# A change to a kernel

A Trainium2 kernel in raw Bass. Each change is traced through the code before it is run; then its result is given, and at the end why.

## The inputs

From the reference program:

~~~python
D_MODEL = 1024
BATCH = 1
SEQ = 256
DEPTH = 2
CHUNK = 64
Q_BLOCK = 128
HEAD_DIM = 64
RMS_EPS = 1e-6
A_HEADS = 4
A_V_DIM = 2 * HEAD_DIM
B_HEADS = 8
IDX_HEADS = 4
IDX_DIM = HEAD_DIM
TOPK_MAX = 256
C_HEADS = D_MODEL // HEAD_DIM
C_LEFT_CHUNKS = 8
C_BAND = (C_LEFT_CHUNKS + 1) * CHUNK
C_REL_CLIP = 128
T5_BUCKETS = 32
T5_MAX_DIST = 1024
T5_HEADS = A_HEADS + B_HEADS
N_GROUPS = 4
EXPERTS_PER_GROUP = 8
N_EXPERTS = N_GROUPS * EXPERTS_PER_GROUP
EXPERT_TOPK = 2
D_EXPERT = D_MODEL // 2
N_EVEN = (DEPTH + 1) // 2
N_ODD = DEPTH // 2
AB_WIDTHS = (A_HEADS * 2 * HEAD_DIM, A_HEADS * 2 * HEAD_DIM, A_HEADS * A_V_DIM,
             B_HEADS * HEAD_DIM, HEAD_DIM, HEAD_DIM, IDX_HEADS * IDX_DIM, IDX_DIM, IDX_HEADS)
AB_SPLITS = tuple(sum(AB_WIDTHS[:i + 1]) for i in range(len(AB_WIDTHS) - 1))
AB_IN = sum(AB_WIDTHS)
AB_OUT = A_HEADS * A_V_DIM + B_HEADS * HEAD_DIM
NEG = -1e30
kernel_name = "hybrid_chunk_causal_diff_dsa_band_hmoe"
def setup_inputs(seed: int = 0) -> dict:
    key = jax.random.key(seed)
    ks = jax.random.split(key, 20)
    f32 = jnp.float32
    def nrm(k, shape, fan_in):
        return jax.random.normal(k, shape, f32) * (fan_in ** -0.5)
    def gain(k, shape):
        return 1.0 + 0.02 * jax.random.normal(k, shape, f32)
    return {
        "x": jax.random.normal(ks[0], (BATCH, SEQ, D_MODEL), f32),
        "t5_bias": 0.2 * jax.random.normal(ks[1], (T5_BUCKETS, T5_HEADS), f32),
        "ln_mix": gain(ks[2], (DEPTH, D_MODEL)),
        "ln_ffn": gain(ks[3], (DEPTH, D_MODEL)),
        "ln_final": gain(ks[4], (D_MODEL,)),
        "ab_w_in": nrm(ks[5], (N_EVEN, D_MODEL, AB_IN), D_MODEL),
        "ab_w_out": nrm(ks[6], (N_EVEN, AB_OUT, D_MODEL), AB_OUT),
        "diff_lambda": 0.1 * jax.random.normal(ks[7], (N_EVEN, 4, HEAD_DIM), f32),
        "diff_subln": gain(ks[8], (N_EVEN, A_V_DIM)),
        "c_w_in": nrm(ks[9], (N_ODD, D_MODEL, 3 * C_HEADS * HEAD_DIM), D_MODEL),
        "c_w_out": nrm(ks[10], (N_ODD, C_HEADS * HEAD_DIM, D_MODEL), C_HEADS * HEAD_DIM),
        "c_rel_bias": 0.2 * jax.random.normal(ks[11], (N_ODD, 2 * C_REL_CLIP + 1, C_HEADS), f32),
        "moe_w_rg": nrm(ks[12], (DEPTH, D_MODEL, N_GROUPS), D_MODEL),
        "moe_b_rg": 0.01 * jax.random.normal(ks[13], (DEPTH, N_GROUPS), f32),
        "moe_w_re": nrm(ks[14], (DEPTH, D_MODEL, N_EXPERTS), D_MODEL),
        "moe_b_re": 0.01 * jax.random.normal(ks[15], (DEPTH, N_EXPERTS), f32),
        "moe_w_gate": nrm(ks[16], (DEPTH, N_EXPERTS, D_MODEL, D_EXPERT), D_MODEL),
        "moe_w_up": nrm(ks[17], (DEPTH, N_EXPERTS, D_MODEL, D_EXPERT), D_MODEL),
        "moe_w_down": nrm(ks[18], (DEPTH, N_EXPERTS, D_EXPERT, D_MODEL), D_EXPERT),
    }
def setup_inputs(seed=0):
    import zlib
    import numpy as np
    out = dict(_drawn_inputs(seed))
    spreads = {}
    factors = {'ln_final': 2.867, 'moe_b_rg': 7.136, 'moe_b_re': 2.922}
    for name, (base, spread) in spreads.items():
        noise = np.random.default_rng([zlib.crc32(name.encode()), seed]).standard_normal(out[name].shape)
        drawn = base * np.exp(spread * noise) if base else spread * noise
        out[name] = __import__('jax').numpy.asarray(drawn.astype(out[name].dtype))
    for name, factor in factors.items():
        out[name] = (out[name] * factor).astype(out[name].dtype)
    return out
~~~

## The kernel

This version passes the check below. Parts that the changes do not touch are left out, as marked.

~~~python
from contextlib import ExitStack
import numpy as np
import concourse.bass as bass
from concourse import mybir
FP32 = mybir.dt.float32
INT32 = mybir.dt.int32
ALU = mybir.AluOpType
ACT = mybir.ActivationFunctionType
AX = mybir.AxisListType
P = 128
SEQ, D, DEPTH = 256, 1024, 2
NT = SEQ // P
NK = D // P
CHUNK = 64
EPS = 1e-6
A_HEADS, B_HEADS, C_HEADS, IDX_HEADS, HD = 4, 8, 16, 4, 64
# ... lines 17 to 19 left out
BUCKETS = 32
# ... lines 21 to 23 left out
GROUPS, PER_GROUP, TOP_EXPERTS = 4, 8, 2
EXPERTS = GROUPS * PER_GROUP
F = D // 2
NF = F // P
ROUTES = GROUPS + EXPERTS
CW = 256
# ... lines 30 to 37 left out
AT_ONCE = 2
SLOTS = P // AT_ONCE
PAIRS = EXPERTS // AT_ONCE
MAX_PASSES = SEQ // SLOTS
# ... lines 42 to 44 left out
UP_CHUNKS = 4
KPU = NK // UP_CHUNKS
CHUNKS = 2 * UP_CHUNKS + NF
BL = SEQ + P - 1
BW = BL + 1
PICKS = NT * AT_ONCE
UNITS = 16
# ... lines 52 to 57 left out
ROUND = PLACES // (PLACES - CHUNKS)
# ... lines 59 to 88 left out
def events(layer):
# ... lines 90 to 102 left out
                step += 1
    return out + [("step", n, None) for n in range(step, UNITS + FLUSH)]
# ... lines 105 to 110 stand in the diff
AREA = SLOTS * (AT_ONCE + 1)
COPIES = AT_ONCE * NT
FIRST_COPIES = 1 + NK // PER_BANK * (COPIES - 1)
# ... lines 114 to 122 left out
def build(nc, x, x_turned, gain0, t5, ln_mix, ln_ffn, ln_final, ab_in, ab_out, lam, subln, c_in, c_out, rel,
          w_rg, b_rg, w_re, b_re, w_gate, w_up, w_down, consts, hot_t5, hot_rel, out):
    ctx = ExitStack()
    with ctx:
        def sb(name, shape, dt=FP32):
            return ctx.enter_context(nc.sbuf_tensor(name, shape, dt))
        def sem(name):
            return ctx.enter_context(nc.semaphore(name))
# ... lines 131 to 137 left out
        mix = sb("mix", [P, 6144])
        gain_att = sb("gain_att", [P, D + ATT * 2 * SEQ])
        wr = sb("wr", [P, NK, ROUTES])
        br_gain = sb("br_gain", [P, DEPTH * ROUTES + 2 * DEPTH * NK])
        br = br_gain[:, 0:DEPTH * ROUTES].rearrange("p (l n) -> p l n", l=DEPTH)
        drop0 = sb("drop0", [P, P])
        sm = sb("sm", [P, 128])
        more_passes = sb("more_passes", [1, 1], INT32)
        PS = ctx.enter_context(nc.psum_tensor("PS", [P, 8, 512], FP32))
        bounce = nc.dram_tensor("bounce", [DEPTH, C_HEADS, BW], FP32, kind="Internal")
        wo = places[:, CHUNKS:PLACES, :].rearrange("p c (k n) -> p c k n", n=D)
        xn = acts[:, 0:NT * D].rearrange("p (t n) -> p t n", t=NT)
        xT = acts[:, NT * D:2 * NT * D].rearrange("p (k n) -> p k n", k=NK)
        kon = acts[:, 2 * NT * D:2 * NT * D + 3 * P + SEQ]
        sorted_x = [acts[:, NT * D:2 * NT * D], acts[:, 0:NT * D]]
        gain = gain_att[:, 0:D]
        att = gain_att[:, D:].rearrange("p (u a n) -> p u a n", u=ATT, a=2)
        ident = kon[:, 0:P]
        before = kon[:, P:2 * P]
        ones = kon[:, 2 * P:3 * P]
        def at(base, *shape):
            n = int(np.prod(shape))
            ap = mix[:, base:base + n]
            if len(shape) == 2:
                ap = ap.rearrange("p (a b) -> p a b", b=shape[1])
            if len(shape) == 3:
                ap = ap.rearrange("p (a b c) -> p a b c", b=shape[1], c=shape[2])
            return ap
# ... lines 166 to 176 left out
        junk = [at(1536, D), at(5120, D)]
        qkC = at(0, 16, SEQ)
        vC = at(4096, NT, D)
# ... lines 180 to 186 stand in the diff
        rank = at(4096, NT, EXPERTS)
        comb = at(4160, NT, EXPERTS)
        tables = at(4224, 3, MAX_PASSES * EXPERTS).bitcast(INT32)
        hid = at(4608, F)
        hidT = gain_att[:, SLOT_W:SLOT_W + F].rearrange("p (a b) -> p a b", a=NF)
        lg = at(4608, NT, ROUTES)
        prod = at(4680, NT, EXPERTS)
        rsm = at(4744, 192)
        chose_before = at(4936, NT, 2 * EXPERTS + 1)
        late, both, early = (at(5066 + 2 * j, NT) for j in range(3))
# ... lines 197 to 210 left out
        rstd = sm[:, 2:4]
        half = sm[:, 4:12]
# ... lines 213 to 220 left out
        gain_col = br_gain[:, DEPTH * ROUTES:DEPTH * ROUTES + 2 * DEPTH * NK]
        left = sm[:, 112:114]
# ... lines 223 to 228 stand in the diff
            n = once(i, c)
            if n is None:
# ... lines 231 to 247 left out
        s_known = sem("counts_copied")
        s_wrg = sem("router_gained")
        s_hturn, s_hgain = sem("h_turned"), sem("h_gained")
        s_gain, s_ss, s_ms, s_rs, s_xn = sem("gain_in"), sem("squares"), sem("mean_sq"), sem("rstd"), sem("normed")
# ... lines 252 to 257 left out
        s_tp, s_pt, s_pv, s_out = sem("p_turned"), sem("pT_ready"), sem("pv_done"), per_layer("out_read")
# ... lines 259 to 262 left out
        s_h = sem("residual")
        s_wr, s_br = per_layer("router_in"), sem("router_bias_in")
        s_lg, s_rd, s_re, s_ch, s_rk = (sem("route_logits"), sem("route_diff"), sem("route_exp"), sem("chosen"), sem("ranked"))
        s_go = per_layer("routed")
        s_used = per_layer("chunks_used")
        s_now, s_pk, s_pw = per_layer("columns_copied"), sem("picked"), per_layer("pick_weighted")
        s_wt, s_base = sem("weights_known"), sem("bases_known")
        s_g, s_xa, s_xd = sem("gathered"), sem("gathered_act"), sem("gathered_dve")
        s_xg, s_pkt, s_pkT = per_layer("xg_ready"), per_layer("pick_turned"), per_layer("pickT_ready")
        s_si, s_hi = per_layer("silu_ready"), per_layer("hidden_ready")
        s_ht, s_hT = per_layer("hid_turned"), per_layer("hidT_ready")
# ... lines 274 to 280 stand in the diff
        block = ctx.enter_context(nc.Block())
        def proj_dst(l, c):
# ... lines 283 to 287 left out
        def _(sp):
            def first_loads():
                rows = place(0).rearrange("p (k n) -> p k n", n=CW)
                for j in range(4):
                    ks = slice(2 * j, 2 * j + 2)
# ... lines 293 to 336 left out
            for l in range(DEPTH):
# ... lines 338 to 356 left out
                for c in range(CHUNKS):
                    if c < IN_CHUNKS[l]:
                        sp.wait_ge(s_proj[l], c + 1)
# ... lines 360 to 362 left out
                sp.wait_ge(s_lo, UNITS * l + UNITS)
                if l == 0:
                    sp.wait_ge(s_ssa, 3 * 4)
                for c in range(OUT_CHUNKS + 1, OUT_CHUNKS + 1 + IN_BIAS):
                    chunk(l, KEPT, KEPT, c)
                for m in range(OUT_CHUNKS):
                    sp.wait_ge(s_od[l], 3 + m + 1)
# ... lines 370 to 376 stand in the diff
                    chunk(l, 1, 1, c)
                for i in range(2, 2 * ROUND):
                    for c in range(0, CHUNKS, 2):
                        if once(i, c) is None:
                            sp.wait_ge(s_used[l], used_before(i, c + 1))
                            two_chunks(l, i, i, c)
                sp.wait_ge(s_go[l], 1)
                trips = sp.snap(sp.value_load(more_passes[0:1, 0:1], min_val=0, max_val=MAX_PASSES - 1) * PAIRS + PAIRS)
# ... lines 385 to 395 left out
        def _(pool):
# ... lines 397 to 457 left out
            for t in range(NT):
                pool.wait_ge(s_ss, 2 * DEPTH * NT + 1 + t)
                pool.tensor_scalar(ssq_eps[:, t:t + 1], ssq[:, 2 * t:2 * t + 1], EPS, None, ALU.add).then_inc(s_ms, 1)
                pool.wait_ge(s_ms, 2 * DEPTH * NT + 2 * t + 1)
                pool.wait_ge(s_ss, 2 * DEPTH * NT + 3 + t)
                pool.tensor_tensor(ssq_eps[:, t:t + 1], ssq[:, 2 * t + 1:2 * t + 2], ssq_eps[:, t:t + 1], ALU.add).then_inc(s_ms, 1)
                pool.wait_ge(s_ms, 2 * DEPTH * NT + 2 * t + 2)
# ... lines 465 to 475 stand in the diff
                act.wait_ge(s_turn, 4 * j + 2 * t + 2)
                act.activation(xT[:, 4:8, t * P:(t + 1) * P], PS[:, 2 * t + 1].rearrange("p (k n) -> p k n", k=4), ACT.Copy)\
                    .then_inc(s_ta, 1)
            def exps(l, u):
                act.wait_ge(s_lo, UNITS * l + u + 1)
# ... lines 481 to 484 left out
            def probs_copy(l, u):
                kind, _, _, n = unit_of(l, u)
# ... lines 487 to 491 left out
            def outputs(l, u):
                kind, i, qt, _ = unit_of(l, u)
# ... lines 494 to 517 left out
            def mixer(l):
                for what, n, _ in events(l):
                    if what == "copy" and l and n == 0:
                        act.wait_ge(s_proj[l], 1)
                        for t in range(NT):
                            act.wait_ge(s_rs, 2 * 2 * l + t + 1)
                            ins = act.activation(vC[:, t, 0:CW], PS[:, 6, t * CW:(t + 1) * CW], ACT.Copy, scale=rstd[:, t:t + 1])
                        ins.then_inc(s_pa[l], 1)
# ... lines 526 to 529 left out
                    elif what == "spread":
                        spread_copy()
# ... lines 532 to 539 stand in the diff
                            exps(l, n)
                        if output_due(n) and unit_of(l, n - FLUSH)[0] == "a":
# ... lines 542 to 544 left out
            act.dma_start(gain_col, gain0).then_inc(s_gcol, 16)
# ... lines 546 to 559 left out
            act.activation(rstd_rows, PS[:, 0, 0:SEQ], ACT.Copy).then_inc(s_rbs, 1)
            act.wait_ge(s_vec, 2)
            act.activation(rows_rel, PS[0:C_HEADS, 5, 0:BW], ACT.Copy).then_inc(s_vecsb, 1)
            act.wait_ge(s_lred, 2)
# ... lines 564 to 571 stand in the diff
                        act.activation(xT[:, 2:4, t * P:(t + 1) * P], PS[:, 2 * t + 1, 0:2 * P].rearrange("p (k n) -> p k n", k=2),
                                       ACT.Copy).then_inc(s_ta, 1)
                def counts_copy(t):
                    act.wait_ge(s_rk, 2 * NT * l + 2 * t + 2)
                    act.activation(known[:, t], PS[:, 5, t * P:t * P + 2 * EXPERTS + 1], ACT.Copy).then_inc(s_known, 1)
# ... lines 577 to 580 left out
                for t in range(NT):
                    act.wait_ge(s_h, 4 * l + 2 * t + 2)
                    squares(2 * l + 1, t, mix[:, (4 + t) * D:(5 + t) * D])
# ... lines 584 to 596 stand in the diff
                    return [entry_of(i, e, j) for j in range(3)]
                def ranges(entries, ready, blocks=slice(0, NK), first_of_all=False):
                    for e in range(AT_ONCE):
                        first, to, second = entries[e]
                        for t, start, at_col in ((0, first, e * SLOTS), (1, second, to + e * SLOTS)):
                            src = acts[:, bass.ds(start + (NT * D if t == 0 else 0), NK * SEQ)].rearrange("p (b n) -> p b n", b=NK)
                            dst = mix[:, bass.ds(at_col, NK * AREA)].rearrange("p (b n) -> p b n", b=NK)
                            if not (first_of_all and e == t == 0):
                                act.wait_ge(s_xg[l], ready + 2 * e + t)
                            act.activation(dst[:, blocks, 0:SLOTS], src[:, blocks, 0:SLOTS], ACT.Copy).then_inc(s_xg[l], 1)
                def first_ranges(to0, first1, to1, second1):
                    def dst(at_col, ks):
                        return mix[:, bass.ds(at_col, NK * AREA)].rearrange("p (b n) -> p b n", b=NK)[:, ks, 0:SLOTS]
                    def sorted0(start, ks):
                        return acts[:, bass.ds(start + NT * D, NK * SEQ)].rearrange("p (b n) -> p b n", b=NK)[:, ks, 0:SLOTS]
                    act.wait_ge(s_xa, NK // PER_BANK * (l + 1))
                    act.activation(xg[:, :, 0:SLOTS], sorted_x[0].rearrange("p (b n) -> p b n", b=NK)[:, :, 0:SLOTS], ACT.Copy)\
                        .then_inc(s_xg[l], 1)
                    for b in range(NK // PER_BANK):
                        ks = slice(b * PER_BANK, (b + 1) * PER_BANK)
# ... lines 617 to 649 stand in the diff
                act.wait_ge(s_base, 3 * l + 2)
                to0, first1 = entry_of(0, 0, 1), entry_of(0, 1, 0)
                for b in range(NK // PER_BANK):
# ... lines 653 to 655 left out
                counts_copy(1)
                act.wait_ge(s_base, 3 * l + 3)
# ... lines 658 to 670 stand in the diff
                with act.Fori(0, trips - (ROUND + LAST)) as i:
                    experts(i + ROUND)
# ... lines 673 to 682 left out
            for n, (t, b) in enumerate(((0, 1), (1, 0))):
                cols = slice(512 * b, 512 * b + 512)
                act.wait_ge(s_hgain, 4 + n + 1)
                act.wait_ge(s_rs, 2 * 2 * DEPTH + t + 1)
                act.activation(xn[:, t, cols], xn[:, t, cols], ACT.Copy, scale=rstd[:, t:t + 1]).then_inc(s_xua, 1)
            act.wait_ge(s_xua, NK // 2 + 2)
            act.dma_start(out[0, P:2 * P, 0:512], xn[:, 1, 0:512]).then_inc(s_final, 16)
        @block.vector
        def _(dve):
            chain = [0]
            def link(ins):
                chain[0] += 1
                ins.then_inc(s_dve, 1)
# ... lines 696 to 702 stand in the diff
                dve.wait_ge(s_turn, 4 * j + 2 * t + 1)
                dve.tensor_copy(xT[:, 0:4, t * P:(t + 1) * P], PS[:, 2 * t].rearrange("p (k n) -> p k n", k=4)).then_inc(s_td, 1)
# ... lines 705 to 795 left out
            def residual(l, q):
                t, n = q // 2, q % 2
# ... lines 798 to 816 stand in the diff
                return group[:, t].unsqueeze(2).broadcast_to((P, GROUPS, PER_GROUP))
# ... lines 818 to 827 stand in the diff
                link(dve.tensor_tensor_scan(upg[:, t], group[:, t], group[:, t], 0.0, ALU.add, ALU.max))
                link(dve.scalar_tensor_tensor(group[:, t], upg[:, t], 1.0, group[:, t], ALU.is_le, ALU.mult))
# ... lines 830 to 843 left out
            def weights(l, t, known=None):
# ... lines 845 to 855 left out
                ins = dve.tensor_tensor(ge(comb[:, t]), by_expert(t), ee.unsqueeze(1).broadcast_to((P, GROUPS, PER_GROUP)), ALU.mult)
                if known is None:
                    link(ins)
                else:
                    ins.then_inc(known, 1)
            def picks(l, t):
# ... lines 862 to 866 left out
                iota = kon[:, 3 * P:3 * P + SEQ]
                link(dve.tensor_scalar(pick[:, t], iota, late[:, t:t + 1], None, ALU.is_equal))
                dve.scalar_tensor_tensor(pick[:, t], iota, early[:, t:t + 1], pick[:, t], ALU.is_equal, ALU.add).then_inc(s_pk, 1)
# ... lines 870 to 876 stand in the diff
                    link(dve.tensor_scalar(tables[0:1, 1, cols], part, float(SLOTS), None, ALU.min))
                    link(dve.tensor_scalar(part, known[0:1, 0, 0:EXPERTS], -1.0, float(SLOTS * j), ALU.mult, ALU.add))
                    link(dve.scalar_tensor_tensor(part, part, 0.0, known[0:1, 1, EXPERTS:2 * EXPERTS], ALU.max, ALU.add))
                    link(dve.tensor_scalar(tables[0:1, 2, cols], part, float(SEQ), None, ALU.min))
            def ranks(l):
                dve.wait_ge(s_known, NT * (l + 1))
# ... lines 883 to 891 left out
            def passes(l):
                link(dve.tensor_tensor(total, known[:, 0, 0:EXPERTS], known[:, 1, 0:EXPERTS], ALU.add))
                link(dve.tensor_reduce(mxc, total, AX.X, ALU.max))
                for j in range(1, MAX_PASSES):
                    link(dve.tensor_scalar(stp[:, j:j + 1], mxc, float(SLOTS * j), None, ALU.is_gt))
                link(dve.tensor_reduce(stp[:, 0:1], stp[:, 1:MAX_PASSES], AX.X, ALU.add))
                later_entries()
                dve.tensor_copy(more_passes[:, :], stp[0:1, 0:1]).then_inc(s_go[l], 1)
# ... lines 900 to 906 stand in the diff
                dve.wait_ge(s_xt[k // 2], 16)
                dve.tensor_scalar(x_gained[:, k], x_raw[:, k], gain_col[:, k:k + 1], None, ALU.mult).then_inc(s_xud, 1)
            dve.wait_ge(s_kon, 16)
            for t in range(NT):
                dve.wait_ge(s_rs, t + 1)
                dve.tensor_scalar(rstd_diag[:, t], ident, rstd[:, t:t + 1], None, ALU.mult).then_inc(s_dg, 1)
            def scale_x():
                dve.wait_ge(s_xua, NK // 2)
                for half in range(2):
                    ks = slice(half * NK // 2, (half + 1) * NK // 2)
# ... lines 917 to 929 left out
            for l in range(DEPTH):
                if l:
# ... lines 932 to 936 left out
                    for half in range(2):
                        ks = slice(half * NK // 2, (half + 1) * NK // 2)
# ... lines 939 to 941 left out
                if l == 0:
                    for t in range(NT):
                        dve.wait_ge(s_turn, 2 * t + 1)
                        dve.tensor_copy(xT[:, 0:2, t * P:(t + 1) * P], PS[:, 2 * t, 0:2 * P].rearrange("p (k n) -> p k n", k=2))\
                            .then_inc(s_td, 1)
                residual(l, 0)
# ... lines 948 to 980 stand in the diff
                trips = dve.snap(more * PAIRS + PAIRS)
# ... lines 982 to 988 stand in the diff
                    dve.wait_ge(s_sca[l], n + 1)
                    dve.tensor_tensor(h[:, t, cols], PS[:, Y_BANK[q]], h[:, t, cols], ALU.add).then_inc(s_add[l], 1)
# ... lines 991 to 1000 left out
                summed(3)
                if l + 1 < DEPTH:
# ... lines 1003 to 1009 stand in the diff
                scaled(2 * DEPTH, t, slice(512 * t, 512 * t + 512))
        @block.tensor
        def _(pe):
            mm = nc.tensor.matmul
# ... lines 1014 to 1028 left out
            def project_tile(l, pos, quarter):
                half, ks = quarter // 2, range(quarter % 2 * NK // 2, (quarter % 2 + 1) * NK // 2)
# ... lines 1031 to 1154 left out
            def out_part(l, q, part, signal=False):
                t, b = q // 2, q % 2
                for m in part:
                    k = m if q == 3 else OUT_ORDER[l][m]
                    if q == 0:
                        pe.wait_ge(s_place[l][CHUNKS + k // KPC], 16)
                    if l:
                        src = qkC[:, k]
                    else:
                        src = qB[:, k - 4] if k >= 4 else xT[:, k]
                    last = mm(PS[:, OUT_BANK[q]], src[:, t * P:(t + 1) * P], wo[:, k // KPC, k % KPC, 512 * b:512 * b + 512],
                              start=(m == 0), stop=(m == NK - 1))
                    if q == 3 and m % KPC == KPC - 1:
                        last.then_inc(s_od[l], 1)
                    elif m == NK - 1:
                        last.then_inc(s_od[l], 1)
# ... lines 1171 to 1209 left out
            def route(l, t, ks=range(NK)):
                if t == 0:
                    pe.wait_ge(s_wrg, l + 1)
                for k in ks:
                    if k == 0:
# ... lines 1215 to 1234 stand in the diff
                        pe.wait_ge(s_known, NT * (l + 1))
                    for kk in range(PER_BANK):
# ... lines 1237 to 1239 left out
            def experts(l):
# ... lines 1241 to 1245 left out
                def up_chunk(i, first, n, rounds, c):
                    part = c // UP_CHUNKS
                    if first and c == 0:
                        pe.wait_ge(s_xa, NK // PER_BANK * (l + 1))
                    if first and 0 < c < NK // PER_BANK - 1:
                        gather(l, 1, [c + 1])
                    if first and c < UP_CHUNKS:
                        pe.wait_ge(s_xg[l], 3 * c + 4)
                    if not first and c == 0:
                        pe.wait_ge(s_xg[l], i * COPIES + FIRST_COPIES)
                    if not first and c == UP_CHUNKS:
                        pe.wait_ge(s_pkT[l], i)
                    chunk_there(n, c, rounds)
                    w = [slot(n, c, e).rearrange("p (k n) -> p k n", k=KPU) for e in range(AT_ONCE)]
                    for kk in range(KPU):
                        k = c % UP_CHUNKS * KPU + kk
                        for e in range(AT_ONCE):
                            last = mm(PS[e * SLOTS:(e + 1) * SLOTS, 2 + part, :], xg[:, k, e * SLOTS:(e + 1) * SLOTS],
                                      w[e][:, kk, :], start=(k == 0), stop=(k == NK - 1))
                    last.then_inc(s_used[l], 1)
                def down_chunk(n, rounds, k):
                    chunk_there(n, 2 * UP_CHUNKS + k, rounds)
                    w = [slot(n, 2 * UP_CHUNKS + k, e) for e in range(AT_ONCE)]
                    for b in range(2):
                        for e in range(AT_ONCE):
                            last = mm(PS[e * SLOTS:(e + 1) * SLOTS, 6 + b, :], hidT[:, k, e * SLOTS:(e + 1) * SLOTS],
                                      w[e][:, 512 * b:512 * b + 512], start=(k == 0), stop=(k == NF - 1))
                    last.then_inc(s_used[l], 1)
                def scatter(q, first=False, final=False):
                    t, b = q // 2, q % 2
                    last = mm(PS[:, Y_BANK[q]], pickT[:, t], ye[:, 512 * b:512 * b + 512], start=first, stop=final)
                    if final:
                        last.then_inc(s_sca[l], 1)
                def ye_there(i):
                    pe.wait_ge(s_ya[l], i + 1)
                    pe.wait_ge(s_yd[l], i + 1)
                    pe.wait_ge(s_pkT[l], i + 1)
                def last_pair(i, n, rounds):
                    for c in range(2 * UP_CHUNKS):
                        up_chunk(i, False, n, rounds, c)
                        if c == 1:
                            ye_there(i - 1)
# ... lines 1288 to 1305 stand in the diff
                                chunk_there(n, 2 * UP_CHUNKS + k, rounds)
                            for e in range(AT_ONCE):
                                last = mm(PS[e * SLOTS:(e + 1) * SLOTS, 6 + b, :], hidT[:, k, e * SLOTS:(e + 1) * SLOTS],
                                          slot(n, 2 * UP_CHUNKS + k, e)[:, 512 * b:512 * b + 512], start=False, stop=(k == NF - 1))
# ... lines 1310 to 1337 stand in the diff
                pe.wait_ge(s_go[l], 1)
                more = pe.value_load(more_passes[0:1, 0:1], min_val=0, max_val=MAX_PASSES - 1)
                rounds = pe.snap(more * (PAIRS // ROUND) + (PAIRS // ROUND - 2))
# ... lines 1341 to 1358 left out
            for l in range(DEPTH):
# ... lines 1360 to 1374 left out
                else:
                    pe.wait_ge(s_out[l], UNITS)
                out_part(l, 2, range(NK))
                pe.wait_ge(s_h, 4 * l + 2)
# ... lines 1379 to 1387 stand in the diff
                turns[0] += 1
                route(l, 1, range(NK // 2))
                pe.wait_ge(s_h, 4 * l + 4)
# ... lines 1391 to 1399 stand in the diff
        "c_w_out", "c_rel_bias", "moe_w_rg", "moe_b_rg", "moe_w_re", "moe_b_re", "moe_w_gate", "moe_w_up", "moe_w_down"]
def shape_constants():
# ... lines 1402 to 1409 left out
    half, exact, far = BUCKETS // 2, BUCKETS // 4, 1024
# ... lines 1411 to 1451 left out
~~~

## The check

Each version is built for the chip and then run in the instruction-level simulator with its race detector on. The run must end, and the outputs must be finite and agree with the reference within bounds. A version can fail by a data race, a semaphore race, a deadlock, NaN or inf, wrong values, a read of memory that it has not written, or a refusal by the build. The simulator fills memory that was never written with NaN and refuses most reads of bytes that still belong to an earlier tile. The race detector takes semaphore waits and drains, with what follows from them, as order. Queue order serves between TensorE's matmuls and transposes, except in the row-tile case below; on another engine it does not order a compute instruction's write after an earlier compute instruction's read, whatever the distance. It also counts as data races, when nothing orders them, two engines on one PSUM bank and 32-partition quadrant, reads included; two matmuls from different row tiles of one tiling mode into one bank and quadrant; and two Pool instructions in which different Q7 cores both read or both write the same 16 partitions, the cores being counted from each operand's start partition. A wait on an engine's compute instruction covers its earlier compute instructions. Most reads of SBUF or PSUM bytes last written under another tensor's name are refused, padding included.

## Change 1, to the kernel above

~~~diff
--- before.py
+++ after.py
@@ -105,6 +105,7 @@
 OUT_ORDER = ([4, 5, 6, 7, 0, 1, 2, 3], [0, 1, 2, 3, 4, 5, 6, 7])
 EARLY = 4
 BLANK = 8
+KEPT_AT_WORK = 3
 OUT_BANK = (6, 7, 4, 5)
 GATHER_BANK = ((0, 1, 2, 3), (6, 7, 4, 5))
 PER_BANK = 2
@@ -180,7 +181,6 @@
         xg = at(0, NK, AREA)
         ye = at(2560, D)
         pick = at(2560, NT, SEQ)
-        logT = at(2560 + SEQ, NT, P)
         known = at(3072, NT, 2 * EXPERTS + 1)
         pickw = at(3584, NT, AT_ONCE * SLOTS)
         pickT = at(3840, NT, P)
@@ -223,6 +223,8 @@
         ssq, ssq_eps = sm[:, 120:124], sm[:, 124:126]
         spare = sm[:, 114:116]
         in_v, out_v = [ab_in, c_in], [ab_out, c_out]
+        def ffn_gain(l, k):
+            return gain_col[:, (DEPTH + l) * NK + k:(DEPTH + l) * NK + k + 1]
         def place(p):
             return places[:, p, :]
         def whole(i, c):
@@ -274,7 +276,6 @@
         s_ya, s_yd = per_layer("ye_act"), per_layer("ye_dve")
         s_sca, s_add = per_layer("scattered"), per_layer("added")
         s_left = sem("left_down")
-        s_lT, s_lc = sem("route_products"), sem("route_copied")
         s_dve, s_final = sem("dve_chain"), sem("final_out")
         def raw_rows(l, heads):
             return bass.AP(bounce, l * C_HEADS * BW, [[1, P], [BW, heads], [1, SEQ]])
@@ -370,7 +371,6 @@
                     chunk(l, 1, 1, m)
                 sp.wait_ge(s_ss, 2 * (2 * l + 1) + 2)
                 chunk(l, KEPT, KEPT, OUT_CHUNKS)
-                sp.wait_ge(s_xn, NT * l + 2)
                 chunk(l, KEPT, KEPT, OUT_CHUNKS + 1 + IN_BIAS)
                 for c in range(OUT_CHUNKS, CHUNKS):
                     sp.wait_ge(s_used[l], used_before(1, c))
@@ -465,11 +465,8 @@
                 pool.tensor_tensor(rstd[:, t:t + 1], ssq_eps[:, t:t + 1], half[:, 0:1], ALU.pow).then_inc(s_rs, 1)
         @block.scalar
         def _(act):
-            gains = [ln_ffn[0:1], ln_ffn[1:2], ln_final.rearrange("(a d) -> a d", a=1)]
-            def load_gain(n):
-                if n:
-                    act.wait_ge(s_xn, NT * n)
-                act.dma_start(gain, gains[n].broadcast_to((P, D))).then_inc(s_gain, 16)
+            def load_gain():
+                act.dma_start(gain, ln_final.rearrange("(a d) -> a d", a=1).broadcast_to((P, D))).then_inc(s_gain, 16)
             def squares(n, t, junk):
                 act.activation(junk, h[:, t], ACT.Square, accum_out=ss[:, t:t + 1]).then_inc(s_ss, 1)
             def turn_copy(j, t):
@@ -532,8 +529,6 @@
                     elif what == "index":
                         index_relu(n)
                     elif what == "step":
-                        if n == 0 and l:
-                            act.wait_ge(s_xn, NT * l)
                         if 2 <= n <= UNITS + 1:
                             probs_copy(l, n - 2)
                         if n < UNITS:
@@ -564,8 +559,6 @@
             act.activation(lsum[:, 2:4], lsum[:, 0:2], ACT.Exp).then_inc(s_lexp, 1)
             for l in range(DEPTH):
                 mixer(l)
-                act.wait_ge(s_pv, UNITS * l + UNITS)
-                load_gain(l)
                 if l == 0:
                     for t in range(NT):
                         act.wait_ge(s_turn, 2 * t + 2)
@@ -584,13 +577,17 @@
                     turn_copy(l + 1, t)
                     if t:
                         counts_copy(0)
-                    act.wait_ge(s_lT, NT * l + t + 1)
-                    act.activation(logT[0:ROUTES, t], PS[0:ROUTES, 6 + t, 0:P], ACT.Copy).then_inc(s_lc, 1)
+                    act.wait_ge(s_rs, 2 * (2 * l + 1) + t + 1)
+                    act.activation(xn[:, t], h[:, t], ACT.Copy, scale=rstd[:, t:t + 1]).then_inc(s_xn, 1)
                     if t == 0:
                         exps_of(0)
                 def gathered_copy(b):
                     act.wait_ge(s_g, NK * l + b + 1)
-                    act.activation(sorted_x[0][:, b * 512:(b + 1) * 512], PS[:, GATHER_BANK[0][b]], ACT.Copy).then_inc(s_xa, 1)
+                    for kk in range(PER_BANK):
+                        k = b * PER_BANK + kk
+                        ins = act.activation(sorted_x[0][:, k * SEQ:(k + 1) * SEQ], PS[:, GATHER_BANK[0][b], kk * SEQ:(kk + 1) * SEQ], ACT.Copy,
+                                             scale=ffn_gain(l, k))
+                    ins.then_inc(s_xa, 1)
                 def entry_of(i, e, j):
                     return act.value_load(tables[0:1, j, bass.ds(i * AT_ONCE + e, 1)], min_val=0, max_val=(SEQ, SLOTS, SEQ)[j])
                 def entries_of(i, e):
@@ -617,33 +614,43 @@
                         bank = PS[:, GATHER_BANK[1][b]]
                         act.wait_ge(s_g, NK * l + NK // PER_BANK + b + 1)
                         act.wait_ge(s_xg[l], 3 * b + 1)
-                        act.activation(dst(to0, ks), bank.rearrange("p (b n) -> p b n", b=PER_BANK)[:, :, 0:SLOTS], ACT.Copy).then_inc(s_xg[l], 1)
+                        for kk in range(PER_BANK):
+                            k = b * PER_BANK + kk
+                            ins = act.activation(mix[:, bass.ds(to0 + k * AREA, SLOTS)], bank[:, kk * SEQ:kk * SEQ + SLOTS], ACT.Copy,
+                                                 scale=ffn_gain(l, k))
+                        ins.then_inc(s_xg[l], 1)
                         act.wait_ge(s_xg[l], 3 * b + 2)
                         act.activation(dst(SLOTS, ks), sorted0(first1, ks), ACT.Copy).then_inc(s_xg[l], 1)
                         act.wait_ge(s_xg[l], 3 * b + 3)
                         for kk in range(PER_BANK):
                             ins = act.activation(mix[:, bass.ds(to1 + (b * PER_BANK + kk) * AREA + SLOTS, SLOTS)],
-                                                 bank[:, bass.ds(second1 + kk * SEQ, SLOTS)], ACT.Copy)
+                                                 bank[:, bass.ds(second1 + kk * SEQ, SLOTS)], ACT.Copy, scale=ffn_gain(l, b * PER_BANK + kk))
                         ins.then_inc(s_xg[l], 1)
                 def experts(i, first=False, final=False):
                     if not final:
                         entries = [entries_of(i + 1, e) for e in range(AT_ONCE)]
                     act.wait_ge(s_used[l], i * CHUNKS + UP_CHUNKS)
-                    if not first:
-                        act.wait_ge(s_ht[l], i)
+                    if first:
+                        act.wait_ge(s_wt, l + 1)
+                    else:
+                        act.wait_ge(s_ht[l], i + 1)
                     act.activation(hid, PS[:, 2], ACT.Silu).then_inc(s_si[l], 1)
-                    if not final:
+                    if not first and not final:
                         act.wait_ge(s_used[l], i * CHUNKS + 2 * UP_CHUNKS)
                         ranges(entries, i * COPIES + FIRST_COPIES)
-                    for half in range(2 if final else 0):
+                    for half in range(2 if first or final else 0):
                         ks = slice(half * NF // 2, (half + 1) * NF // 2)
-                        act.wait_ge(s_ht[l], i + 1 + half)
+                        act.wait_ge(s_ht[l], i + (1 if first else 2) + half)
                         act.activation(hidT[:, ks], PS[:, 2 + half, half * F // 2:(half + 1) * F // 2].rearrange("p (k n) -> p k n", k=NF // 2),
                                        ACT.Copy).then_inc(s_hT[l], 1)
+                    if first:
+                        ranges(entries, FIRST_COPIES)
                     if final:
                         act.wait_ge(s_left, l + 1)
+                    elif first:
+                        act.wait_ge(s_used[l], CHUNKS)
                     else:
-                        act.wait_ge(s_ht[l], i + 1)
+                        act.wait_ge(s_ht[l], i + 2)
                         act.activation(hidT, PS[:, 2].rearrange("p (k n) -> p k n", k=NF), ACT.Copy).then_inc(s_hT[l], 1)
                         act.wait_ge(s_used[l], i * CHUNKS + CHUNKS)
                     act.activation(ye[:, 0:512], PS[:, 6], ACT.Copy).then_inc(s_ya[l], 1)
@@ -658,13 +665,13 @@
                 second1 = act.value_load(tables[0:1, 2, 1:2], min_val=0, max_val=P)
                 first_ranges(to0, first1, to1, second1)
                 act.activation(sm[:, 126:127], half[:, 0:1], ACT.Silu)
-                act.wait_ge(s_go[l], 1)
                 experts(0, first=True)
                 for n in range(1, ROUND):
                     experts(n)
+                act.wait_ge(s_go[l], 1)
                 if l + 1 == DEPTH:
                     act.wait_ge(s_used[l], KEPT * CHUNKS + OUT_CHUNKS + ONCE)
-                    load_gain(DEPTH)
+                    load_gain()
                 act.wait_ge(s_go[l], 1)
                 more = act.value_load(more_passes[0:1, 0:1], min_val=0, max_val=MAX_PASSES - 1)
                 trips = act.snap(more * PAIRS + PAIRS)
@@ -696,7 +703,7 @@
                 dve.wait_ge(s_dve, chain[0])
             def scaled(n, t, cols=slice(0, D)):
                 dve.wait_ge(s_rs, 2 * n + t + 1)
-                dve.wait_ge(s_gain, 16 * (DEPTH + 1))
+                dve.wait_ge(s_gain, 16)
                 dve.scalar_tensor_tensor(xn[:, t, cols], h[:, t, cols], rstd[:, t:t + 1], gain[:, cols], ALU.mult, ALU.mult)\
                     .then_inc(s_xn, 1)
             def turn_copy(j, t):
@@ -798,19 +805,13 @@
                 dve.wait_ge(s_od[l], q + 1 if q < 3 else 3 + OUT_CHUNKS)
                 dve.tensor_tensor(h[:, t, 512 * n:512 * n + 512], PS[:, OUT_BANK[q]], h[:, t, 512 * n:512 * n + 512], ALU.add)\
                     .then_inc(s_h, 1)
-            def rescaled(l, t):
-                dve.wait_ge(s_h, 4 * l + 2 * t + 2)
-                dve.wait_ge(s_rs, 2 * (2 * l + 1) + t + 1)
-                dve.wait_ge(s_gain, 16 * (l + 1))
-                dve.scalar_tensor_tensor(xn[:, t], h[:, t], rstd[:, t:t + 1], gain, ALU.mult, ALU.mult).then_inc(s_xn, 1)
             rsm_view = lambda o, n: rsm[:, o:o + NT * n].rearrange("p (t n) -> p t n", n=n)
             group, upg = rsm_view(48, GROUPS), rsm_view(56, GROUPS)
             es, sel, t8 = rsm_view(64, PER_GROUP), rsm_view(80, PER_GROUP), rsm_view(96, 8)
             mor, sam, upe = rsm_view(112, PER_GROUP), rsm_view(128, PER_GROUP), rsm_view(144, PER_GROUP)
             gm, gs, em, es1, cnt, fac = (rsm[:, 160 + 2 * j:162 + 2 * j] for j in range(6))
-            mxc, stp = rsm[:, 180:181], rsm[:, 184:188]
+            mxc, stp, total = drop0[:, 108:109], drop0[:, 104:108], drop0[:, 72:72 + EXPERTS]
             chose = chose_before[:, :, 0:EXPERTS]
-            total = prod[:, 0]
             def ge(a):
                 return a.rearrange("p (g e) -> p g e", g=GROUPS)
             def by_expert(t):
@@ -818,10 +819,11 @@
             def route(l, t):
                 def col(a):
                     return a[:, t:t + 1]
+                dve.wait_ge(s_rs, 2 * (2 * l + 1) + t + 1)
                 dve.wait_ge(s_lg, NT * l + t + 1)
                 if t == 0:
                     dve.wait_ge(s_br, 16 * 4)
-                link(dve.scalar_tensor_tensor(lg[:, t], PS[:, 6 + t, P:P + ROUTES], rstd[:, t:t + 1], br[:, l], ALU.mult, ALU.add))
+                link(dve.scalar_tensor_tensor(lg[:, t], PS[:, 6 + t, 0:ROUTES], rstd[:, t:t + 1], br[:, l], ALU.mult, ALU.add))
                 link(dve.tensor_reduce(col(gm), lg[:, t, 0:GROUPS], AX.X, ALU.max))
                 dve.tensor_scalar(rd_g[:, t], lg[:, t, 0:GROUPS], col(gm), None, ALU.subtract).then_inc(s_rd, 1)
                 link(dve.tensor_scalar(group[:, t], lg[:, t, 0:GROUPS], col(gm), None, ALU.is_equal))
@@ -870,7 +872,7 @@
             def later_entries():
                 for j in range(1, MAX_PASSES):
                     cols = slice(j * EXPERTS, (j + 1) * EXPERTS)
-                    part = prod[0:1, 1]
+                    part = total[0:1]
                     dve.tensor_scalar(tables[0:1, 0, cols], known[0:1, 0, EXPERTS:2 * EXPERTS], float(SLOTS * j), float(SEQ),
                                       ALU.add, ALU.min)
                     link(dve.tensor_scalar(part, known[0:1, 0, 0:EXPERTS], -float(SLOTS * j), 0.0, ALU.add, ALU.max))
@@ -900,7 +902,10 @@
             def gathered_copy(l, b):
                 dve.wait_ge(s_g, NK * l + NK // PER_BANK + b + 1)
                 dve.wait_ge(s_xg[l], 3 * b + 4)
-                dve.tensor_copy(sorted_x[1][:, b * 512:(b + 1) * 512], PS[:, GATHER_BANK[1][b]]).then_inc(s_xd, 1)
+                ks = (DEPTH + l) * NK + b * PER_BANK
+                dve.tensor_tensor(sorted_x[1][:, b * 512:(b + 1) * 512].rearrange("p (k n) -> p k n", k=PER_BANK),
+                                  PS[:, GATHER_BANK[1][b]].rearrange("p (k n) -> p k n", k=PER_BANK),
+                                  gain_col[:, ks:ks + PER_BANK].unsqueeze(2).broadcast_to((P, PER_BANK, SEQ)), ALU.mult).then_inc(s_xd, 1)
             dve.memset(drop0[:, :], 0.0).then_inc(s_blank, 1)
             dve.wait_ge(s_gcol, 16)
             for k in range(0, NK, 2):
@@ -948,33 +953,33 @@
                 residual(l, 1)
                 residual(l, 2)
                 turn_copy(l + 1, 0)
-                rescaled(l, 0)
+                dve.wait_ge(s_ss, 2 * (2 * l + 1) + 1)
                 link(dve.memset(chose_before[:, :, EXPERTS:EXPERTS + 1], 0.0))
                 route(l, 0)
                 turn_copy(l + 1, 1)
                 residual(l, 3)
                 picks(l, 0)
-                rescaled(l, 1)
                 route(l, 1)
                 picks(l, 1)
                 ranks(l)
                 for b in range(NK // PER_BANK):
                     gathered_copy(l, b)
-                passes(l)
-                def experts(i, final=False):
+                def experts(i, first=False, final=False):
                     dve.wait_ge(s_used[l], i * CHUNKS + 2 * UP_CHUNKS)
                     dve.wait_ge(s_si[l], i + 1)
-                    if final:
+                    if first or final:
                         for half in range(2):
                             fs = slice(half * F // 2, (half + 1) * F // 2)
                             dve.tensor_tensor(hid[:, fs], PS[:, 3, fs], hid[:, fs], ALU.mult).then_inc(s_hi[l], 1)
                     else:
                         dve.tensor_tensor(hid, PS[:, 3], hid, ALU.mult).then_inc(s_hi[l], 1)
                     dve.wait_ge(s_pkt[l], i + 1)
-                    dve.tensor_copy(pickT, PS[:, 2 if final else 3, 0:NT * P].rearrange("p (t n) -> p t n", t=NT)).then_inc(s_pkT[l], 1)
+                    dve.tensor_copy(pickT, PS[:, 2 if first or final else 3, 0:NT * P].rearrange("p (t n) -> p t n", t=NT)).then_inc(s_pkT[l], 1)
+                    if first:
+                        passes(l)
                     dve.wait_ge(s_used[l], i * CHUNKS + CHUNKS)
                     dve.tensor_copy(ye[:, 512:1024], PS[:, 7]).then_inc(s_yd[l], 1)
-                experts(0)
+                experts(0, first=True)
                 experts(1)
                 dve.wait_ge(s_go[l], 1)
                 more = dve.value_load(more_passes[0:1, 0:1], min_val=0, max_val=MAX_PASSES - 1)
@@ -982,7 +987,7 @@
                 with dve.Fori(0, trips - (PEELED + LAST)) as i:
                     experts(i + PEELED)
                 for n in range(LAST, 0, -1):
-                    experts(trips - n, n == 1)
+                    experts(trips - n, final=(n == 1))
                 def summed(n):
                     q = LAST_ADDED[n]
                     t, cols = q // 2, slice(512 * (q % 2), 512 * (q % 2) + 512)
@@ -1003,7 +1008,7 @@
                     for q in range(1, 4):
                         gained_turn(q)
                 dve.wait_ge(s_add[l], 4)
-            dve.wait_ge(s_gain, 16 * (DEPTH + 1))
+            dve.wait_ge(s_gain, 16)
             for t in range(NT):
                 cols = slice(512 * (1 - t), 512 * (1 - t) + 512)
                 dve.tensor_tensor(xn[:, t, cols], h[:, t, cols], gain[:, cols], ALU.mult).then_inc(s_hgain, 1)
@@ -1215,20 +1220,20 @@
                         pe.wait_ge(s_td, turns[0])
                     if k == NK // 2:
                         pe.wait_ge(s_ta, turns[0])
-                    last = mm(PS[0:ROUTES, 6 + t, 0:P], wr[:, k, :], xT[:, k, t * P:(t + 1) * P], start=(k == 0), stop=(k == NK - 1))
+                    last = mm(PS[:, 6 + t, 0:ROUTES], xT[:, k, t * P:(t + 1) * P], wr[:, k, :], start=(k == 0), stop=(k == NK - 1))
                 if NK - 1 in ks:
-                    last.then_inc(s_lT, 1)
-            def route_back(l, t):
-                pe.wait_ge(s_lc, NT * l + t + 1)
-                nc.tensor.transpose(PS[:, 6 + t, P:P + ROUTES], logT[0:ROUTES, t], ident[0:ROUTES, 0:ROUTES]).then_inc(s_lg, 1)
+                    last.then_inc(s_lg, 1)
             def ranks(l, t):
                 pe.wait_ge(s_ch, NT * l + t + 1)
                 o = t * P
                 mm(PS[:, 4, o:o + EXPERTS], before, chose_before[:, t, 0:EXPERTS], start=True, stop=False)
                 mm(PS[:, 4, o:o + EXPERTS], ones, chose_before[:, t, EXPERTS:2 * EXPERTS], start=False, stop=True).then_inc(s_rk, 1)
+                if t:
+                    pe.wait_ge(s_known, NT * l + t)
                 mm(PS[:, 5, o:o + 2 * EXPERTS + 1], ones, chose_before[:, t], start=True, stop=True).then_inc(s_rk, 1)
             def gather(l, t, banks=range(NK // PER_BANK)):
                 pe.wait_ge(s_pk, NT * l + t + 1)
+                pe.wait_ge(s_xn, NT * l + t + 1)
                 for b in banks:
                     bank = GATHER_BANK[t][b]
                     if bank == 5:
@@ -1288,18 +1293,18 @@
                         if c % 2:
                             scatter(c // 2)
                     for half in range(2):
-                        pe.wait_ge(s_hi[l], i + 1 + half)
+                        pe.wait_ge(s_hi[l], i + 2 + half)
                         for k in range(half * NF // 2, (half + 1) * NF // 2):
                             last = nc.tensor.transpose(PS[:, 2 + half, k * P:(k + 1) * P], hid[:, k * P:(k + 1) * P], ident)
                         last.then_inc(s_ht[l], 1)
-                    pe.wait_ge(s_hT[l], i + 1)
+                    pe.wait_ge(s_hT[l], i + 2)
                     down_chunk(n, rounds, 0)
                     pe.wait_ge(s_pw[l], i * PICKS + PICKS)
                     for t in range(NT):
                         last = nc.tensor.transpose(PS[:, 2, t * P:(t + 1) * P], pickw[:, t], ident)
                     last.then_inc(s_pkt[l], 1)
                     down_chunk(n, rounds, 1)
-                    pe.wait_ge(s_hT[l], i + 2)
+                    pe.wait_ge(s_hT[l], i + 3)
                     for b in range(2):
                         for k in range(NF // 2, NF):
                             if b == 0:
@@ -1310,28 +1315,43 @@
                         if b == 0:
                             last.then_inc(s_left, 1)
                     last.then_inc(s_used[l], NF // 2)
-                def pair(i, n, rounds=0, first=False, second=False):
+                def first_pair():
                     for c in range(2 * UP_CHUNKS):
-                        up_chunk(i, first, n, rounds, c)
-                    if not first:
-                        ye_there(i - 1)
-                        scatter(0, second)
-                        scatter(1, second)
-                    pe.wait_ge(s_hi[l], i + 1)
+                        up_chunk(0, True, 0, 0, c)
+                    for half in range(2):
+                        pe.wait_ge(s_hi[l], 1 + half)
+                        for k in range(half * NF // 2, (half + 1) * NF // 2):
+                            last = nc.tensor.transpose(PS[:, 2 + half, k * P:(k + 1) * P], hid[:, k * P:(k + 1) * P], ident)
+                        last.then_inc(s_ht[l], 1)
+                    for k in range(NF):
+                        if k % 2 == 0:
+                            pe.wait_ge(s_hT[l], 1 + k // 2)
+                        down_chunk(0, 0, k)
+                        if k == 0:
+                            pe.wait_ge(s_pw[l], PICKS)
+                            for t in range(NT):
+                                last = nc.tensor.transpose(PS[:, 2, t * P:(t + 1) * P], pickw[:, t], ident)
+                            last.then_inc(s_pkt[l], 1)
+                def pair(i, n, rounds=0, second=False):
+                    for c in range(2 * UP_CHUNKS):
+                        up_chunk(i, False, n, rounds, c)
+                    ye_there(i - 1)
+                    scatter(0, second)
+                    scatter(1, second)
+                    pe.wait_ge(s_hi[l], i + 2)
                     for k in range(NF):
                         last = nc.tensor.transpose(PS[:, 2, k * P:(k + 1) * P], hid[:, k * P:(k + 1) * P], ident)
                     last.then_inc(s_ht[l], 1)
-                    if not first:
-                        scatter(2, second)
-                        scatter(3, second)
+                    scatter(2, second)
+                    scatter(3, second)
                     pe.wait_ge(s_pw[l], i * PICKS + PICKS)
                     for t in range(NT):
                         last = nc.tensor.transpose(PS[:, 3, t * P:(t + 1) * P], pickw[:, t], ident)
                     last.then_inc(s_pkt[l], 1)
-                    pe.wait_ge(s_hT[l], i + 1)
+                    pe.wait_ge(s_hT[l], i + 2)
                     for k in range(NF):
                         down_chunk(n, rounds, k)
-                pair(0, 0, first=True)
+                first_pair()
                 pair(1, 1, second=True)
                 for n in range(2, ROUND):
                     pair(n, n)
@@ -1379,9 +1399,7 @@
                 turn(0)
                 out_part(l, 3, [0])
                 route(l, 0)
-                out_part(l, 3, [1])
-                route_back(l, 0)
-                out_part(l, 3, [2, 3])
+                out_part(l, 3, [1, 2, 3])
                 pe.wait_ge(s_h, 4 * l + 3)
                 half_turn(1, 0)
                 out_part(l, 3, range(4, NK))
@@ -1391,9 +1409,10 @@
                 half_turn(1, 1)
                 ranks(l, 0)
                 route(l, 1, range(NK // 2, NK))
-                route_back(l, 1)
                 gather(l, 0)
                 ranks(l, 1)
+                for _ in range(KEPT_AT_WORK):
+                    mm(PS[:, GATHER_BANK[1][0], 0:SEQ], ones, pick[:, 0], start=True, stop=True)
                 gather(l, 1, range(2))
                 experts(l)
 _INS = ["x", "x_turned", "gain_column", "t5_bias", "ln_mix", "ln_ffn", "ln_final", "ab_w_in", "ab_w_out", "diff_lambda", "diff_subln", "c_w_in",
~~~

### Trace

1. The hunks in order:
 - `KEPT_AT_WORK = 3` is added.
 - `logT` is dropped. `ffn_gain` reads `gain_col`. `s_lT` and `s_lc` go.
 - SP loses the `s_xn` wait before chunk `OUT_CHUNKS + 1 + IN_BIAS`.
 - ACT's `load_gain` serves only `ln_final`. The `s_xn` wait at step 0 goes.
 - ACT writes `xn` with rstd and increments `s_xn`. The gather copies apply the gain.
 - ACT `experts` treats `first` in halves, with new `s_wt`, `s_ht` and `s_hT` counts.
 - The DVE `s_gain` wait becomes 16. `rescaled` goes.
 - `mxc`, `stp` and `total` move to `drop0`. Logits come from `PS[:, 6 + t, 0:ROUTES]`. `passes` moves into `experts(0)`.
 - PE writes the logits directly. `ranks` gains an `s_known` wait, `gather` gains an `s_xn` wait, and three dummy matmuls go to bank 6.
 - `first_pair` replaces `pair(0, 0, first=True)`. Pick transposes now go to bank 2.

2. Does the removed SP wait expose `gain_att`? The line just before is `sp.wait_ge(s_ss, 2 * (2 * l + 1) + 2)`. That increment is the t=1 square, which waits `s_h` at 4l+4, after all four output projections. The attention work is behind that, and the feed-forward gain is no longer held there. Closed.

3. Is the direct logit matmul legal? lhsT is `xT[:, k, t*P:(t+1)*P]` [128,128], rhs is `wr[:, k, :]` [128,36], and the output is [128,36] in bank 6+t. Bank 6 was last read by `residual(l, 0)` and bank 7 by `residual(l, 1)`. The `s_td` wait in PE's `route` follows both on DVE. DVE reads after `s_lg` and `s_rs`. Closed.

4. Is bank 5 safe between the two `ranks` calls? ACT's `counts_copy(0)` reads it while `ranks(l, 1)` would write it. The new `pe.wait_ge(s_known, NT * l + t)` with t=1 orders them. ACT needs only `s_rk` from `ranks(l, 0)`, which PE has issued already, so no cycle forms. Bank 4's t=0 reader is DVE `picks(l, 0)`, which precedes `route(l, 1)` and so `s_ch` at NT*l+2.

5. The dummy matmuls write bank 6, columns 0:256, from `ones` and `pick[:, 0]`. The `s_pk` wait in `gather(l, 0)` precedes them and covers the DVE logit read. `gather(l, 1)` then overwrites the bank on PE with start. Harmless.

6. Is the gain placed correctly? The gathered tile for k holds features k*128+p on partition p, and `ffn_gain(l, k)` is column (DEPTH+l)*NK+k, [P,1]. The DVE form takes two adjacent columns broadcast over 256, which matches k = 2b and 2b+1. `xn` is written after `s_rs`, and `gather` waits `s_xn` at NT*l+t+1. The values agree.

7. Does `passes` read bytes already replaced? `known` (mix 3072..3201) lies under `ye[:, 512:1024]`, which DVE writes after `passes`. The linked operations finish the reads first. `tables` ends at 4608, where `hid` begins. `prod` and `rsm` lie in `hid`, hence the move to `drop0`. Its other uses are in left-out lines, so no verdict rests there.

8. Counters by hand. `first_pair` raises `s_ht` by 2, so pair 1 brings it to 3. ACT waits i+2 = 3 before copying and i+1 = 2 before writing `hid`. `s_hi` and `s_hT` likewise reach 2 and then 3, and PE waits i+2 = 3. For middle i the value is i+2. The last pair gives i+2 and i+3, matching `i + 2 + half` and `i + 3`. No wait is too high.

9. Banks inside `first_pair`. The half-0 transposes fill bank 2 after `s_hi` 1, so ACT's Silu read of bank 2 is over. The half-1 transposes fill bank 3 after `s_hi` 2, so DVE's read of bank 3 is over. ACT copies each half after `s_ht` 1 and 2. PE waits `s_hT` 1, runs down chunk 0, waits `s_pw`, and transposes `pickw` into `PS[:, 2, t * P:(t + 1) * P]`. The ACT read of bank 2 is covered by `s_hT` 1.

10. Who reads bank 2 next, and who writes it next? DVE in `experts(0, first=True)` runs `dve.wait_ge(s_pkt[l], i + 1)` and then `tensor_copy(pickT, PS[:, 2 if first or final else 3, ...])`, incrementing `s_pkT` to 1. PE goes on with down chunks 1..3 into banks 6 and 7, where only `s_hT` 2 at k=2 and `chunk_there` hold it. It then enters `pair(1, 1, second=True)`. `up_chunk(1, False, 1, 0, 0)` has part = 0, so it writes `PS[e * SLOTS:..., 2 + part, :]`, which is bank 2, all 512 columns, in every quadrant.

11. Which wait puts that write after the DVE copy?
 - At c = 0 the wait is `s_xg` at i*COPIES+FIRST_COPIES = 4+13 = 17. All of these are increments of ACT range copies, and ACT's path there passes `s_used`, `s_ht` 1 and 2, and `s_hT`. Those reach DVE only through `s_hi` 2, which precedes the `pickT` copy in DVE's program.
 - `chunk_there` concerns the weight DMA. The SP lines shown for the second set wait on `s_od` and `s_used`, PE's own counters. SP's `s_go` wait comes only after the early chunks.
 - `s_pkT[l]` is waited for only at `c == UP_CHUNKS`, i.e. c = 4, after c = 0..3 have written bank 2. That wait suited the old layout, where the pick transposes sat in bank 3, which c = 4..7 write.
 No printed line orders the two.

12. Could elapsed time excuse it? Three down chunks separate `s_pkt` from the write, so the values probably survive. The checker counts order by waits, however, and the Trainium skill's PSUM page says accesses by two engines to one bank and quadrant must be guarded by semaphore, since the hardware does not arbitrate. `last_pair` also uses bank 2, but only `scatter` follows it, so the exposure is specific to the first pair.

13. Is ACT's Silu write of `hid` in `experts(0)` guarded? `act.wait_ge(s_wt, l + 1)` follows the last weight product on DVE, which covers earlier scratch use. The placement of `weights` within `ranks` is in left-out lines. This is at most a secondary doubt.

14. Weighing: counters, shapes, gain and allocation hold. The unordered pair is DVE's `pickT` read of bank 2 against PE's `up_chunk(1, ..., c=0)` write. It is met in layer 0 on every schedule, because no wait covers it. The forecast is a data race report on PSUM bank 2.

Verdict before the run: it fails with a data race (chance of passing: 8 in 100).

### Result

The version failed with a data race.

~~~text
PsumBankConflict: PSUM bank conflict (core 0): PE WRITE(PS) and the earlier DVE READ(PS) both use PSUM bank 2, partitions 0-31, and nothing orders them: the earlier instruction is DVE instruction #241 and engine PE is only synchronized with DVE instructions through #240.
Prior Instruction I-4321 : DVE TensorCopy wait:S[pick_turned0]>=1 out=[dt.float32@mix_set+3840:[[6144, 128], [1, 256]]] in=[dt.float32@PS_set+1024:[[4096, 128], [1, 256]]]  update:S[pickT_ready0]++1
Current Instruction I-5631 :  PE Matmult wait:S[loaded0_12]>=32 out=[dt.float32@PS_set+1024:[[4096, 64], [1, 512]]] in=[dt.float32@places_set+24576:[[32768, 128], [1, 512]], dt.float32@mix_set:[[6144, 128], [1, 64]]] start_tensor_calc=True stop_tensor_calc=False tile_size=(128, 64) tile_position=(0, 0) 
~~~

## Trying a fix

Steps 10 and 11 found it: I-4321 is DVE's `pickT` copy out of bank 2, I-5631 the c = 0 matmul of `pair(1, 1, second=True)`. PE is synchronized only through DVE #240; the copy is #241. PE needs `s_pkT[l]` at 1 before that pair.

~~~diff
--- before.py
+++ after.py
@@ -1353,4 +1353,5 @@
                         down_chunk(n, rounds, k)
                 first_pair()
+                pe.wait_ge(s_pkT[l], 1)
                 pair(1, 1, second=True)
                 for n in range(2, ROUND):
~~~

The wait is met by the very copy named in the message, before any bank 2 write of pair 1, in both layers. DVE reaches that copy after `s_pkt` 1, which PE raises inside `first_pair`, so no cycle forms. Later pairs keep pick transposes in bank 3, covered at `c == UP_CHUNKS`. The remaining risk is a hidden fault, likely in the reuse of `drop0` or in left-out Pool lines; the printed counts give no sign of one. Chance of passing: 80 in 100.

The patched version passed the check.

The run confirms the added wait; the patched version was not run on a chip. The patch cures the fault and gives up the first up chunks of pair 1 running beside the `pickT` copy. For i = 1 the wait at `c == UP_CHUNKS` is now redundant. The forecast's "Later pairs keep pick transposes in bank 3" is false of `last_pair`, which uses bank 2. Its remark on Pool lines was a guess.

## Why change 1 failed

The rule is the checker's: two engines on one PSUM bank and 32-partition quadrant need an order, reads included.

Before the change the first pair's pick transposes went to bank 3. The next matmul to write that bank was the one at c = 4, right behind the wait on `s_pkT`. The change moved the transposes to bank 2 and left the wait where it was.

On a chip nothing guards the two accesses, and an overlap would raise `PSUM_COLLISION`. Three down chunks lie between them; whether they overlap there was not run.

The trace in hindsight. The forecast was right. Step 11 decided it: the 17 recounts as 4 + 13, and no printed wait covers the `pickT` copy.

At least four statements are false. Step 11 says ACT's path "passes `s_used`, `s_ht` 1 and 2, and `s_hT`"; ACT only increments `s_hT`, and the printed waits there are `s_used`, `s_wt`, `s_ht` and its own `s_xg`. Step 12 says of `last_pair` that "only `scatter` follows it"; `down_chunk(n, rounds, 1)` and the second-half down matmuls follow the bank 2 transposes, in banks 6 and 7. Step 2 calls the `s_ss` wait "the line just before" the removed SP wait; `chunk(l, KEPT, KEPT, OUT_CHUNKS)` stands between them, though the wait still precedes the later chunk. Step 11 says `s_pkT[l]` is waited for "only at `c == UP_CHUNKS`"; `ye_there` waits for it too, but in `pair` that comes after all the up chunks, so the finding stands.

Step 4's bank 4 reader, step 6's gathered layout and step 7's `drop0` rest on left-out lines. Step 13's doubt about `s_wt` stands unchanged in the patched version, which passed, so the simulator does not object to it.

To carry over. When a transpose result moves to another PSUM bank, find the next writer of the new bank and check that the existing wait on the reader's semaphore comes before that write, not before the old bank's next write.
